# A change to a kernel

A Trainium2 kernel in raw Bass. Each change is traced through the code before it is run; then its result is given, and at the end why.

## The inputs

From the reference program:

~~~python
D_MODEL = 1024
BATCH = 1
SEQ = 512
DEPTH = 2
DEC_BATCH = 8
DEC_SEQ = 4
PAST_LEN = 256
PAGE_SIZE = 128
HEAD_DIM = 64
N_HEADS_A = 6
N_KV_A = 2
N_HEADS_B = 6
N_IDX_HEADS = 4
IDX_DIM = 64
TOPK_MAX = 256
POOL_WINDOWS = (2, 4, 8, 16)
N_POOL_GROUPS = 4
POOL_GROUP_DIM = 64
POOL_STATE = 15
WIDTH_A = N_HEADS_A * HEAD_DIM
WIDTH_KV_A = N_KV_A * HEAD_DIM
WIDTH_B = N_HEADS_B * HEAD_DIM
WIDTH_C = N_POOL_GROUPS * POOL_GROUP_DIM
MIX_WIDTH = WIDTH_A + WIDTH_B + WIDTH_C
IN_SPLITS = (WIDTH_A, WIDTH_KV_A, WIDTH_KV_A, N_IDX_HEADS * IDX_DIM, IDX_DIM, N_IDX_HEADS, WIDTH_B, WIDTH_B, WIDTH_B, WIDTH_C)
IN_WIDTH = sum(IN_SPLITS)
D_FF = 2816
CONV_WIDTH = 3
PLE_DIM = 256
ROPE_THETA = 10000.0
Q_BLOCK = 128
EPS = 1e-6
kernel_name = 'hybrid_dsa_stickbreak_pool_decoder_step'
~~~

The reference program's inputs, by name, type and shape:

~~~text
x_prompt: float32 [1, 512, 1024]
x_sample: float32 [8, 4, 1024]
cache_a_k: float32 [2, 20, 128, 2, 64]
cache_a_v: float32 [2, 20, 128, 2, 64]
cache_idx_k: float32 [2, 20, 128, 64]
cache_b_k: float32 [2, 20, 128, 6, 64]
cache_b_v: float32 [2, 20, 128, 6, 64]
state_pool: float32 [2, 8, 15, 256]
state_conv: float32 [2, 8, 2, 2816]
page_table: int32 [8, 2]
p_prompt: float32 [2, 1, 512, 256]
p_sample: float32 [2, 8, 4, 256]
g_attn: float32 [2, 1024]
w_in: float32 [2, 1024, 2372]
g_q_a: float32 [2, 64]
g_k_a: float32 [2, 64]
w_pool: float32 [2, 4, 64, 64]
pool_scale: float32 [2, 256]
w_out: float32 [2, 1024, 1024]
g_ffn: float32 [2, 1024]
w_up: float32 [2, 1024, 5632]
conv_w: float32 [2, 3, 2816]
conv_b: float32 [2, 2816]
w_down: float32 [2, 2816, 1024]
g_ple: float32 [2, 1024]
w_ple_gate: float32 [2, 1024, 1024]
w_ple_proj: float32 [2, 256, 1024]
~~~

## The kernel

This version passes the check below. Parts that the changes do not touch are left out, as marked.

~~~python
from contextlib import ExitStack
import concourse.bass as bass
import numpy as np
from concourse import mybir
F32 = mybir.dt.float32
F32R = mybir.dt.float32r
BF16 = mybir.dt.bfloat16
I32 = mybir.dt.int32
ALU = mybir.AluOpType
ACT = mybir.ActivationFunctionType
AX = mybir.AxisListType
P = 128
D = 1024
KD = D // P
LAYERS = 2
TP = 512
NB = 8
NS = 4
TS = NB * NS
T = TP + TS
HALF = T // 2
# ... lines 22 to 25 left out
HD = 64
DFF = 2816
KF = DFF // P
PLE = 256
EPS = 1e-6
TOKW = [P, P, P, P, TS]
TILES = len(TOKW)
# ... lines 33 to 35 left out
U_IN, U_U, U_OUT, U_UP, U_DOWN, U_PROJ, U_GATE = 0, 20, 22, 30, 74, 98, 100
UNITS = 108
RAW, SPLIT = 4, 2
DOWN_K = [8, 8, 6]
TOPK_P, TOPK_S = 128, 65
MASKED = -3.0e38
TAKEN = -3.4e38
CUT = -3.2e38
PADDED = -3.1e38
NEG = -1.0e30
KEYS_S = PAST + TS
ROUNDS = TOPK_P // 8
# ... lines 48 to 54 stand in the diff
NV = 114
F_QA, F_KA, F_QI, F_KI, F_QB, F_KB = 0, 3, 4, 6, 7, 10
CH_BLOCKS = [(F_QA, 4), (F_QI, 3), (F_QB, 3), (F_KB, 3)]
def shape_constants():
    p, c = np.arange(P)[:, None], np.arange(P)[None, :]
    a = np.zeros((P, NC), np.float32)
# ... lines 61 to 67 stand in the diff
    for m in range(2):
# ... lines 69 to 95 left out
    def step(self):
        self.n += 1
        return 1
    def value(self, n=None):
        return self.base + (self.n if n is None else n)
def build(nc, t_in, t_out):
    ctx = ExitStack()
    with ctx:
# ... lines 104 to 111 left out
        con = sb("con", [P, NC])
# ... lines 113 to 117 left out
        a_tmp = sb("a_tmp", [P, 2, T])
        r_all = sb("r_all", [P, T])
        att = ExitStack()
        featT = sb("featT", [P, 13, T], F32, att)
        V = sb("V", [P, TILES, 512], F32, att)
        dcon = sb("dcon", [P, ND], F32, att)
        wi = sb("wi", [P, TILES, 4], F32, att)
        part = ExitStack()
        score = sb("score", [P, 2, TP], F32, part)
        relu_s = sb("relu_s", [P, 2, TP], F32, part)
        bias_p = sb("bias_p", [P, 3, TP], BF16, part)
# ... lines 129 to 131 left out
        m8 = sb("m8", [P, 8], F32, part)
# ... lines 133 to 140 left out
        u_tok = sb("u_tok", [P, 512], F32, part)
        stage = ExitStack()
        x_tok = sb("x_tok", [P, TILES, 512], F32, stage)
        r_tok = sb("r_tok", [P, TILES, 512], F32, stage)
        t1 = sb("t1", [P, 512], F32, stage)
        t2 = sb("t2", [P, 512], F32, stage)
        gains = sb("gains", [P, 2, HD], F32, stage)
        hstat = sb("hstat", [P, TILES, 8], F32, stage)
# ... lines 149 to 191 left out
        p_tok = sb("p_tok", [P, TILES, PLE], F32, ple)
        pH = sb("pH", [P, 2, T], F32R, ple)
        pL = sb("pL", [P, 2, T], F32R, ple)
        projT = sb("projT", [P, KD, T], F32, ple)
# ... lines 196 to 201 left out
        ps = ctx.enter_context(nc.psum_tensor("ps", [P, 8, 512], F32))
        per_layer = {}
        def sg(name, per=1):
            s = ctx.enter_context(nc.semaphore(name))
            per_layer[s.name] = per
            return s
# ... lines 208 to 212 left out
        w_hi, w_lo, w_used = sg("w_hi", UNITS), sg("w_lo", UNITS), sg("w_used", UNITS)
# ... lines 214 to 225 stand in the diff
        ph_tr, ph_ev, u_zero = sg("ph_tr", 1), sg("ph_ev", 1), sg("u_zero", 1)
        u_cp = sg("u_cp", 1)
        uo_tr, uo_ev, uo_out = sg("uo_tr", 1), sg("uo_ev", 1), sg("uo_out", 32)
# ... lines 229 to 231 left out
        i_mm, i_relu, i_sc, i_diag, sel_ok = sg("i_mm", 12), sg("i_relu", 12), sg("i_sc", 12), sg("i_diag", 3), sg("sel_ok", 3)
# ... lines 233 to 245 left out
        v_mul, f_hi, f_lo, g_keep = sg("v_mul", KF), sg("f_hi", KF), sg("f_lo", KF), sg("g_keep", KF)
        p_ld, pp_tr, pp_hi, pp_lo = sg("p_ld", 32), sg("pp_tr", 1), sg("pp_hi", 3), sg("pp_lo", 3)
        pr_mm, pr_ev, gt_sig = sg("pr_mm", 6), sg("pr_ev", 8), sg("gt_sig", 8)
        kp_tr, kp_ev, kp_out = sg("kp_tr", 6), sg("kp_ev", 6), sg("kp_out", 32)
# ... lines 250 to 262 stand in the diff
        def halves(ap2):
            return ap2.rearrange("p (h n) -> p h n", h=2)
        def psh(b):
            return ps[:, b:b + 2, 0:HALF]
# ... lines 267 to 282 left out
        def bz(h, i, c0=0, n=None):
# ... lines 284 to 296 left out
                def at(s, n):
                    return l * per_layer[s.name] + n
# ... lines 299 to 406 left out
        def _(pool):
            with pool.Fori(0, LAYERS) as l:
                L = bass.ds(l, 1)
                def at(s, n):
                    return l * per_layer[s.name] + n
                def store(name, t, inner, src, landed):
                    if t < 4:
                        to = t_out[name + "_p"][L, 0, P * t:P * t + P].rearrange(f"o p {inner} -> (o p) {'(n d)' if inner == 'n d' else 'd'}")
                    else:
                        to = t_out[name + "_s"][L].rearrange(f"o b s {inner} -> (o b s) {'(n d)' if inner == 'n d' else 'd'}")
                    pool.dma_start(to, src[0:TOKW[t]]).then_inc(landed, 16)
# ... lines 418 to 424 left out
                for t in range(TILES):
                    pool.wait_ge(p_ev, at(p_ev, 5 + t + 1))
                    hold(pool)
                    store("a_v", t, "n d", V[:, t, 0:128], kv_out)
# ... lines 429 to 466 stand in the diff
                hold(pool)
                pool.wait_ge(uo_out, at(uo_out, 32))
# ... lines 469 to 500 left out
        def _(act):
            with act.Fori(0, LAYERS) as l:
                steps = Steps(l, ACT_STEPS)
                def at(s, n):
                    return l * per_layer[s.name] + n
                def copy(out, in_, scale=1.0):
                    return act.activation(out, in_, ACT.Copy, scale=scale)
                def split(u, i=0, per_turn=0):
                    n = u + i * per_turn
                    act.wait_ge(w_ld[u % RAW], at(w_ld[u % RAW], (per_turn // RAW * 16) * i + ld_value(u)))
                    act.wait_ge(w_used, at(w_used, n + 1))
                    cols = unit_cols(u)
                    for a, b in cols:
                        ins = copy(w_H[u % SPLIT][:, a:b], w_raw[u % RAW][:, a:b])
                    ins.then_inc(w_hi, 1)
                def square(n, slot, h, turn=0, reused=True):
                    act.wait_ge(h_new, at(h_new, turn + n + 1))
# ... lines 518 to 528 stand in the diff
                copy(vecT[:, :], ps[:, 0, 0:NV]).then_inc(vec_ev, 1)
                split(0)
                split(1)
                for k in range(KD):
# ... lines 533 to 541 stand in the diff
# ... lines 542 to 545 left out
# ... lines 546 to 551 stand in the diff
                    for t in range(TILES):
# ... lines 553 to 568 left out
                        elif c == 3:
                            act.wait_ge(t_mm, at(t_mm, 10 + t + 1))
                            copy(r_tok[0:n, t, 0:384], src[:, 0:384]).then_inc(plain_ok, 1)
                        else:
                            copy(V[0:n, t, 128:512], src[:, 0:384]).then_inc(p_ev, 1)
# ... lines 574 to 580 stand in the diff
                ins.then_inc(ph_ev, 1)
                for m in range(2):
                    act.wait_ge(w_used, at(w_used, U_U + m + SPLIT + 1))
                    b = U_BANK[m]
                    copy(u_p[:, m, 15:15 + HALF], ps[:, b[0], 0:HALF])
# ... lines 586 to 599 stand in the diff
                        blk = Lb[:, h % 2, BOFF[i]:BOFF[i] + BN[i]]
                        act.wait_ge(b_min, at(b_min, 4 * h + i + 1))
                        act.activation(blk, blk, ACT.Exp).then_inc(act_step, steps.step())
                    for i in range(4):
# ... lines 604 to 610 stand in the diff
# ... lines 611 to 613 left out
                    for i in range(4):
                        act.activation(Ab[:, BOFF[i]:BOFF[i] + BN[i]], bz(h, i), ACT.Exp).then_inc(b_exp, 1)
                    if h + 2 < 6:
                        softplus(h + 2)
# ... lines 618 to 625 stand in the diff
                        W = P * (t + 1)
# ... lines 627 to 680 left out
                for n in range(2):
                    copy(aH[:, 3 * n:3 * n + 3, TP:T], ps[:, 3 * n, 0:96].rearrange("p (j q) -> p j q", q=TS)).then_inc(d_hi, 1)
                for m in range(KD):
# ... lines 684 to 692 stand in the diff
                    act.wait_ge(w_used, at(w_used, 2 * f + U_UP + SPLIT + 1))
                    act.wait_ge(g_pre, at(g_pre, f + 1))
                    copy(G[:, slot, 2:2 + HALF], ps[:, b, 0:HALF])
# ... lines 696 to 711 left out
                with act.Fori(0, 2) as i:
                    for j in range(12):
                        split(U_DOWN + j + 2, i, 12)
                        if j % 3 == 2:
                            square(2 * KD + j // 3, j // 3 % 2, hT[:, bass.ds(4 * i + j // 3, 1), :].rearrange("p o n -> p (o n)"), 4 * i)
                root(2)
                act.wait_ge(pp_tr, at(pp_tr, 1))
# ... lines 719 to 729 stand in the diff
                        m = 4 * q + mm
                        if mm < 3:
# ... lines 732 to 741 stand in the diff
                    act.wait_ge(w_used, at(w_used, U_GATE + m + SPLIT + 1))
                    if m >= 2:
                        act.wait_ge(h_new, at(h_new, 3 * KD + m - 1))
# ... lines 745 to 747 left out
        def _(dve):
# ... lines 749 to 764 left out
            with dve.Fori(0, LAYERS) as l:
                steps = Steps(l, DVE_STEPS)
                def at(s, n):
                    return l * per_layer[s.name] + n
                def split(u, i=0, per_turn=0):
                    dve.wait_ge(w_hi, at(w_hi, u + i * per_turn + 1))
                    for a, b in unit_cols(u):
                        ins = dve.tensor_tensor(w_L[u % SPLIT][:, a:b], w_raw[u % RAW][:, a:b],
                                                w_H[u % SPLIT][:, a:b].bitcast(F32), ALU.subtract)
# ... lines 774 to 785 stand in the diff
                            dve.wait_ge(a_lo, at(a_lo, 8 * i + k - 1))
                        dve.scalar_tensor_tensor(a_tmp[:, k % 2, :], hT[:, k, :], vec((V_ATTN, V_FFN, V_PLE)[i] + k), r_all[:, :],
                                                 ALU.mult, ALU.mult).then_inc(a_t, 1)
                        if k >= 1:
                            dve.wait_ge(a_hi, at(a_hi, 8 * i + k))
                            lo(aL[:, k - 1, :], a_tmp[:, (k - 1) % 2, :], aH[:, k - 1, :]).then_inc(a_lo, 1)
                    dve.wait_ge(a_hi, at(a_hi, 8 * i + 8))
                    lo(aL[:, 7, :], a_tmp[:, 1, :], aH[:, 7, :]).then_inc(a_lo, 1)
                split(0)
                split(1)
                dve.wait_ge(vec_ev, at(vec_ev, 1))
                norm(0)
                dve.memset(hstat[:, :, :], 1.0).then_inc(hs_one, 1)
                dve.wait_ge(lay_ld, at(lay_ld, 6 * 16))
# ... lines 800 to 806 stand in the diff
                        total.then_inc(dve_step, steps.step())
                        dve.wait_ge(dve_step, steps.value())
# ... lines 809 to 840 left out
                def index(t):
                    n = TOKW[t]
                    dve.wait_ge(t_mm, at(t_mm, t + 1))
                    if t == 0:
# ... lines 845 to 852 stand in the diff
                        if c == 2:
                            for t in ((0,), (1,), (2,), (3, 4))[j]:
                                dve.wait_ge(p_ev, at(p_ev, 5 + t + 1))
                                index(t)
                        if j < 3:
                            split(4 * c + j + 2)
                    if c == 0:
                        dve.wait_ge(hs_one, at(hs_one, 1))
# ... lines 861 to 872 stand in the diff
                    ins = dve.tensor_copy(u_c[:, m, :].rearrange("p (b r) -> p b r", r=15), u_s[:, m, :, NS:])
                ins.then_inc(u_cp, 1)
# ... lines 875 to 906 stand in the diff
                        dve.tensor_scalar(Lb[:, h % 2, BOFF[i]:BOFF[i] + BN[i]], bz(h, i), 40.0, None, ALU.min).then_inc(b_min, 1)
                def soft_max0(h):
                    for i in range(4):
                        blk = Lb[:, h % 2, BOFF[i]:BOFF[i] + BN[i]]
# ... lines 911 to 933 stand in the diff
                    if m >= 2:
                        dve.wait_ge(q_exp, at(q_exp, m - 1))
                    dve.tensor_reduce(stat[:, m % 2, 0:1], ps[:, m % 2, 0:P * (t + 1)], AX.X, ALU.max).then_inc(dve_step, steps.step())
# ... lines 937 to 1084 left out
                with dve.Fori(0, 2) as i:
                    for j in range(4):
                        for q in range(3):
                            split(U_DOWN + 3 * j + q + 2, i, 12)
# ... lines 1089 to 1112 stand in the diff
                for m in range(KD):
                    if m + 2 < KD:
                        split(U_GATE + m + 2)
                    dve.wait_ge(gt_sig, at(gt_sig, m + 1))
# ... lines 1117 to 1124 stand in the diff
                dve.wait_ge(y_tr, i + 1)
                dve.tensor_copy(xy[0:n, t, 512 * b:512 * b + 512], ps[0:n, i % 8, :]).then_inc(y_ev, 1)
        @block.tensor
        def _(pe):
# ... lines 1129 to 1139 left out
            with pe.Fori(0, LAYERS) as l:
                def at(s, n):
                    return l * per_layer[s.name] + n
# ... lines 1143 to 1146 left out
                def dense(bank, u, blocks, xH, xL, first, last, c0=0, stride=P, norm_=None):
                    H, Lo = w_H[u % SPLIT], w_L[u % SPLIT]
                    for n, k in enumerate(blocks):
                        if norm_ is not None:
                            pe.wait_ge(a_lo, at(a_lo, 8 * norm_ + k + 1))
                        w = slice(c0 + stride * n, c0 + stride * n + P)
                        for half in range(2):
                            x = slice(HALF * half, HALF * half + HALF)
                            mm = tri_product(ps[:, bank + half, 0:HALF], H[:, w], Lo[:, w], xH[:, k, x], xL[:, k, x],
                                             first and n == 0, last and n == len(blocks) - 1)
# ... lines 1157 to 1164 stand in the diff
                for k in range(KD):
# ... lines 1166 to 1174 left out
                def turn(c, t):
# ... lines 1176 to 1178 left out
                    else:
# ... lines 1180 to 1192 stand in the diff
                        u = 4 * c + k // 2
# ... lines 1194 to 1198 left out
                        for t in range(TILES):
# ... lines 1200 to 1204 left out
                            mm = tri_product(ps[0:n, i % 7, 0:w], aH[:, k, tok], aL[:, k, tok], wh, wl, k == 0, k == KD - 1)
                            if k == KD - 1 and t < TILES - 1:
# ... lines 1207 to 1216 stand in the diff
                for m in range(2):
# ... lines 1218 to 1228 left out
                for m in range(2):
# ... lines 1230 to 1245 stand in the diff
                        pe.wait_ge(b_exp, at(b_exp, 4 * (h - 1)))
# ... lines 1247 to 1258 left out
                def b_out(h):
                    if h >= 1:
                        pe.wait_ge(b_lo, at(b_lo, h))
                    for i in range(4):
                        pe.wait_ge(b_exp, at(b_exp, 4 * h + i + 1))
# ... lines 1264 to 1270 stand in the diff
                for h in range(6):
                    b_out(h)
                    if h + 2 < 6:
# ... lines 1274 to 1281 stand in the diff
                    if m >= 2:
# ... lines 1283 to 1432 left out
                with pe.Fori(0, KF // 2) as i:
                    for j in range(4):
                        n = 4 * i + j
                        pe.wait_ge(w_lo, at(w_lo, RAW + U_UP + n + 1))
# ... lines 1437 to 1445 stand in the diff
                        for q in range(3):
                            u = U_DOWN + 3 * j + q
# ... lines 1448 to 1453 stand in the diff
                    square_sum(2, 3, 4 * i)
# ... lines 1455 to 1457 left out
                for t in range(TILES):
# ... lines 1459 to 1475 stand in the diff
                    for mm_ in range(4):
# ... lines 1477 to 1483 stand in the diff
# ... lines 1484 to 1486 left out
                    else:
# ... lines 1488 to 1501 stand in the diff
# ... lines 1502 to 1513 left out
    for kind, lead, rows in (("p", (LAYERS, 1), TP), ("s", (LAYERS, NB), NS)):
# ... lines 1515 to 1518 left out
def kernel(**inputs):
# ... lines 1520 to 1522 left out
    arrays, t_in, t_out = {}, {}, {}
    given = {name: np.ascontiguousarray(inputs[name]) for name in _INS}
    given["con"], given["dcon"] = shape_constants()
    for name, a in given.items():
        arrays[f"in_{name}"] = a
        t_in[name] = nc.dram_tensor(f"in_{name}", a.shape, mybir.dt.from_np(a.dtype), kind="ExternalInput").ap()
    for name, shape in _outputs():
        t_out[name] = nc.dram_tensor(f"out_{name}", shape, F32, kind="ExternalOutput").ap()
# ... lines 1531 to 1533 left out
~~~

## The check

Each version is built for the chip and then run in the instruction-level simulator with its race detector on. The run must end, and the outputs must be finite and agree with the reference within bounds. A version can fail by a data race, a semaphore race, a deadlock, NaN or inf, wrong values, a read of memory that it has not written, or a refusal by the build. The simulator fills memory that was never written with NaN and refuses most reads of bytes that still belong to an earlier tile. The race detector takes semaphore waits and drains, with what follows from them, as order. Queue order serves between TensorE's matmuls and transposes, except in the row-tile case below; on another engine it does not order a compute instruction's write after an earlier compute instruction's read, whatever the distance. It also counts as data races, when nothing orders them, two engines on one PSUM bank and 32-partition quadrant, reads included; two matmuls from different row tiles of one tiling mode into one bank and quadrant; and two Pool instructions in which different Q7 cores both read or both write the same 16 partitions, the cores being counted from each operand's start partition. A wait on an engine's compute instruction covers its earlier compute instructions. Most reads of SBUF or PSUM bytes last written under another tensor's name are refused, padding included.

## Change 1, to the kernel above

~~~diff
--- before.py
+++ after.py
@@ -48,7 +48,7 @@
 GROUP_K = (2, 3, 5, 6, 7)
 C_ID, C_NTRI, C_NONE, C_ONE, C_M01, C_BB, C_BA, C_INVW, C_INV16, C_EPS, C_1 = 0, 128, 256, 384, 512, 640, 768, 896, 898, 930, 931
 NC = 932
-ACT_STEPS, DVE_STEPS = 26, 222
+ACT_STEPS, DVE_STEPS = 30, 221
 D_COS, D_SIN, D_MA, D_MB, D_BB = 0, 320, 640, 928, 1120
 ND = 1152
 V_ATTN, V_FFN, V_PLE, V_CW, V_CB, V_PS = 0, 8, 16, 24, 90, 112
@@ -61,7 +61,7 @@
     a[:, C_ID:C_ID + P] = p == c
     a[:, C_NTRI:C_NTRI + P] = -(p >= c).astype(np.float32)
     a[:, C_NONE:C_NONE + P] = -1.0
-    a[:, C_ONE:C_ONE + P] = 1.0
+    a[:, C_ONE:C_ONE + P] = 1.0 / D
     a[:, C_M01:C_M01 + P] = p < c
     a[:, C_BB:C_BB + P] = np.where(p < c, 0.0, NEG)
     a[:, C_BA:C_BA + P] = np.where(c <= p, 0.0, NEG)
@@ -214,12 +214,12 @@
         vec_ld, vec_tr, vec_ev = sg("vec_ld", 6 * 16), sg("vec_tr", 1), sg("vec_ev", 1)
         lay_ld = sg("lay_ld", 6 * 16)
         h_new = sg("h_new", 24)
-        n_sq, n_ss, n_std, n_rec = sg("n_sq", 24), sg("n_ss", 24), sg("n_std", 3), sg("n_rec", 3)
+        n_sq, n_ss, n_rec = sg("n_sq", 24), sg("n_ss", 24), sg("n_rec", 3)
         a_t, a_hi, a_lo = sg("a_t", 24), sg("a_hi", 24), sg("a_lo", 24)
         p_mm, p_ev = sg("p_mm", 20), sg("p_ev", 15)
         rope_ok, plain_ok = sg("rope_ok", 10), sg("plain_ok", 10)
         hs_one = sg("hs_one", 1)
-        hs_ss, hs_std = sg("hs_ss", 1), sg("hs_std", 1)
+        hs_ss, hs_rec = sg("hs_ss", 1), sg("hs_rec", 1)
         t_mm, t_ev = sg("t_mm", 20), sg("t_ev", 20)
         ak_out, ix_out, bk_out, kv_out = sg("ak_out", 80), sg("ix_out", 80), sg("bk_out", 80), sg("kv_out", 160)
         u_ev = sg("u_ev", 2)
@@ -250,13 +250,15 @@
         dve_step, act_step = sg("dve_step", 0), sg("act_step", 0)
         held = sg("held", 0)
         ident = con[:, C_ID:C_ID + P]
-        ntri, nones, ones = con[:, C_NTRI:C_NTRI + P], con[:, C_NONE:C_NONE + P], con[:, C_ONE:C_ONE + P]
+        ntri, nones, mean = con[:, C_NTRI:C_NTRI + P], con[:, C_NONE:C_NONE + P], con[:, C_ONE:C_ONE + P]
         eps, one = con[:, C_EPS:C_EPS + 1], con[:, C_1:C_1 + 1]
         id_bf, bb_bf, ba_bf = con_bf[:, 0, :], con_bf[:, 1, :], con_bf[:, 2, :]
         def hold(eng):
             eng.sem_inc(held, 1)
-        DOWN_BANK = [0, 2, 4, 2]
-        KEEP_BANK = [3, 4, 5, 6, 7, 6]
+        DOWN_BANK = [0, 4, 6, 4]
+        SUM_BANK = [6, 6, 2]
+        PP_BANK, PROJ_BANK = [0, 1, 4], [0, 4, 6]
+        KEEP_BANK = [6, 7, 6, 7, 6, 7]
         U_BANK = [(4, 5), (6, 0)]
         def act_at(of, f):
             return of[:, bass.ds(f, 1), :].rearrange("p o n -> p (o n)")
@@ -429,38 +431,38 @@
                     pool.wait_ge(rope_ok, at(rope_ok, 5 + t + 1))
                     hold(pool)
                     store("idx_k", t, "d", r_tok[:, t, 256:320], ix_out)
-                for t in range(TILES):
-                    pool.wait_ge(plain_ok, at(plain_ok, 5 + t + 1))
-                    hold(pool)
-                    store("b_k", t, "n d", r_tok[:, t, 0:384], bk_out)
-                for t in range(TILES):
-                    pool.wait_ge(p_ev, at(p_ev, 10 + t + 1))
-                    hold(pool)
-                    store("b_v", t, "n d", V[:, t, 128:512], kv_out)
-                pool.wait_ge(uo_ev, at(uo_ev, 1))
-                hold(pool)
-                pool.dma_start(t_out["pool_s"][L].rearrange("o b r c -> (o b r) c"), u_tok[0:NB * 15, 0:256]).then_inc(uo_out, 16)
-                pool.dma_start(t_out["pool_p"][L, 0].rearrange("o r c -> (o r) c"), u_tok[0:15, 256:512]).then_inc(uo_out, 16)
                 def causal(t):
                     pool.wait_ge(i_sc, at(i_sc, 4 * t))
                     hold(pool)
                     blk = score[:, (t - 1) % 2, P * t:P * t + P]
                     pool.affine_select(out=blk, in_=blk, compare_op=ALU.is_ge, fill=MASKED, base=0,
                                        pattern=[[-1, P]], channel_multiplier=1).then_inc(i_diag, 1)
+                for t in range(TILES):
+                    pool.wait_ge(plain_ok, at(plain_ok, 5 + t + 1))
+                    hold(pool)
+                    store("b_k", t, "n d", r_tok[:, t, 0:384], bk_out)
+                causal(1)
+                for t in range(TILES):
+                    pool.wait_ge(p_ev, at(p_ev, 10 + t + 1))
+                    hold(pool)
+                    store("b_v", t, "n d", V[:, t, 128:512], kv_out)
+                causal(2)
+                pool.wait_ge(uo_ev, at(uo_ev, 1))
+                hold(pool)
+                pool.dma_start(t_out["pool_s"][L].rearrange("o b r c -> (o b r) c"), u_tok[0:NB * 15, 0:256]).then_inc(uo_out, 16)
+                pool.dma_start(t_out["pool_p"][L, 0].rearrange("o r c -> (o r) c"), u_tok[0:15, 256:512]).then_inc(uo_out, 16)
                 def diag(h):
                     for i in range(4):
                         pool.wait_ge(b_max, at(b_max, 4 * h + i + 1))
                         hold(pool)
                         blk = Lb[:, h % 2, BOFF[i]:BOFF[i] + P]
                         pool.tensor_tensor(blk, blk, con[:, C_M01:C_M01 + P], ALU.mult).then_inc(b_diag, 1)
-                causal(1)
+                causal(3)
                 diag(0)
                 diag(1)
                 for h in range(6):
                     if h + 2 < 6:
                         diag(h + 2)
-                    if h in (1, 3):
-                        causal(2 + h // 2)
                 pool.wait_ge(y_hi, at(y_hi, 2))
                 hold(pool)
                 pool.wait_ge(y_lo, at(y_lo, 2))
@@ -518,11 +520,15 @@
                     if reused:
                         act.wait_ge(n_ss, at(n_ss, turn + n - 1))
                     act.activation(a_tmp[:, slot, :], h, ACT.Square).then_inc(n_sq, 1)
+                def inverse(out, mean_sq, scale=1.0):
+                    act.activation(out, mean_sq, ACT.Ln, bias=eps, scale=scale).then_inc(act_step, steps.step())
+                    act.wait_ge(act_step, steps.value())
+                    return act.activation(out, out, ACT.Exp, scale=-0.5)
                 def root(i):
                     act.wait_ge(n_ss, at(n_ss, 8 * i + 8))
-                    act.activation(halves(r_all[:, :]), psh(6), ACT.Sqrt, bias=eps, scale=1.0 / D).then_inc(n_std, 1)
-                def normed_hi(i):
-                    for k in range(KD):
+                    inverse(halves(r_all[:, :]), psh(SUM_BANK[i])).then_inc(n_rec, 1)
+                def normed_hi(i, k0=0, k1=KD):
+                    for k in range(k0, k1):
                         act.wait_ge(a_t, at(a_t, 8 * i + k + 1))
                         copy(aH[:, k, :], a_tmp[:, k % 2, :]).then_inc(a_hi, 1)
                 act.wait_ge(vec_tr, at(vec_tr, 1))
@@ -533,9 +539,19 @@
                     square(k, k % 2, hT[:, k, :], reused=k >= 2)
                 root(0)
                 normed_hi(0)
+                def relu(t, e0, e1):
+                    for e in range(e0, e1):
+                        n = 4 * (t - 1) + e
+                        act.wait_ge(i_mm, at(i_mm, n + 1))
+                        if n >= 2:
+                            act.wait_ge(i_sc, at(i_sc, n - 1))
+                        act.activation(relu_s[:, n % 2, 0:P * (t + 1)], ps[:, 7, 0:P * (t + 1)], ACT.Relu,
+                                       scale=0.125).then_inc(i_relu, 1)
                 for c in range(5):
                     for j in range(4):
                         u = 4 * c + j
+                        if c >= 3 and j in (0, 2):
+                            relu(c - 2, j, 2 if j == 0 else 3)
                         if c >= 1:
                             for t in range(TILES):
                                 if GROUP_K[t] // 2 != j:
@@ -546,6 +562,8 @@
                                 out = featT[:, f0:f0 + nb, P * t:P * t + n]
                                 in_ = ps[:, 7, 0:nb * P].rearrange("p (b q) -> p b q", q=P)[:, :, 0:n]
                                 copy(out, in_, 0.125 if c == 3 else 1.0).then_inc(t_ev, 1)
+                        if c >= 3 and j == 3:
+                            relu(c - 2, 3, 4)
                         if j < 3:
                             split(u + 2)
                     width = CHUNK[c][1] - CHUNK[c][0]
@@ -574,7 +592,7 @@
                     split(4 * c + 5)
                     if c == 0:
                         act.wait_ge(hs_ss, at(hs_ss, 1))
-                        act.activation(hstat[:, :, :], hstat[:, :, :], ACT.Sqrt, bias=eps, scale=1.0 / HD).then_inc(hs_std, 1)
+                        inverse(hstat[:, :, :], hstat[:, :, :]).then_inc(hs_rec, 1)
                 act.wait_ge(ph_tr, at(ph_tr, 1))
                 for m in range(2):
                     ins = copy(u_s[:, m, :, 0:15], ps[:, 7, 128 * m:128 * m + 120].rearrange("p (b r) -> p b r", r=15))
@@ -586,14 +604,6 @@
                     copy(u_p[:, m, 15 + HALF:15 + TP], ps[:, b[1], 0:TP - HALF])
                     copy(u_s[:, m, :, 15:19], ps[:, b[1], TP - HALF:HALF].rearrange("p (b s) -> p b s", s=NS)).then_inc(u_ev, 1)
                     split(U_U + m + 2)
-                def relu(t, e0, e1):
-                    for e in range(e0, e1):
-                        n = 4 * (t - 1) + e
-                        act.wait_ge(i_mm, at(i_mm, n + 1))
-                        if n >= 2:
-                            act.wait_ge(i_sc, at(i_sc, n - 1))
-                        act.activation(relu_s[:, n % 2, 0:P * (t + 1)], ps[:, 7, 0:P * (t + 1)], ACT.Relu,
-                                       scale=0.125).then_inc(i_relu, 1)
                 def softplus(h):
                     first = steps.n
                     for i in range(4):
@@ -604,7 +614,7 @@
                         blk = Lb[:, h % 2, BOFF[i]:BOFF[i] + BN[i]]
                         act.wait_ge(act_step, steps.value(first + i + 1))
                         act.activation(blk, blk, ACT.Ln, bias=one).then_inc(b_ln, 1)
-                relu(1, 0, 4)
+                relu(3, 0, 4)
                 softplus(0)
                 softplus(1)
                 for h in range(6):
@@ -618,8 +628,6 @@
                     half = slice(HD * (h % 2), HD * (h % 2) + HD)
                     act.wait_ge(b_o, at(b_o, h + 1))
                     copy(aH[half, 3 + h // 2, 0:TP], ps[half, 6, :]).then_inc(b_hi, 1)
-                    if h < 4:
-                        relu(2 + h // 2, 2 * (h % 2), 2 * (h % 2) + 2)
                 for m in range(25):
                     if m < 24:
                         t = m // 6
@@ -684,9 +692,9 @@
                     split(U_OUT + m + 2)
                     square(KD + m, m % 2, hT[:, m, :])
                 root(1)
-                normed_hi(1)
                 act.wait_ge(st_tr, at(st_tr, 1))
                 copy(stT[:, :, :], ps[:, 5, 0:KF * 2 * NB].rearrange("p (f b) -> p f b", b=2 * NB)).then_inc(st_ev, 1)
+                normed_hi(1)
                 def ffn(slot, f, k, uo, i=0, per_turn=0):
                     split(U_UP + uo + 2, i, per_turn)
                     b = 4 * slot
@@ -719,11 +727,11 @@
                 for b in range(3):
                     nt = 2 if b < 2 else 1
                     n = nt * P if b < 2 else TS
-                    src = ps[:, b, 0:nt * 256].rearrange("p (t k q) -> p k t q", k=2, q=P)
+                    src = ps[:, PP_BANK[b], 0:nt * 256].rearrange("p (t k q) -> p k t q", k=2, q=P)
                     if b < 2:
                         ins = copy(pH[:, :, 256 * b:256 * b + 256].rearrange("p k (t q) -> p k t q", q=P), src)
                     else:
-                        ins = copy(pH[:, :, TP:T], ps[:, b, 0:256].rearrange("p (k q) -> p k q", q=P)[:, :, 0:TS])
+                        ins = copy(pH[:, :, TP:T], ps[:, PP_BANK[b], 0:256].rearrange("p (k q) -> p k q", q=P)[:, :, 0:TS])
                     ins.then_inc(pp_hi, 1)
                 for q in range(2):
                     for mm in range(4):
@@ -732,10 +740,9 @@
                             act.wait_ge(pr_mm, at(pr_mm, 3 * q + mm + 1))
                         else:
                             act.wait_ge(w_used, at(w_used, U_PROJ + q + SPLIT + 1))
-                        copy(halves(projT[:, m, :]), psh(2 * (m % 3))).then_inc(pr_ev, 1)
+                        copy(halves(projT[:, m, :]), psh(PROJ_BANK[m % 3])).then_inc(pr_ev, 1)
+                        normed_hi(2, m, m + 1)
                     split(U_PROJ + q + 2)
-                    if q == 0:
-                        normed_hi(2)
                 for m in range(KD):
                     if m + 2 < KD:
                         split(U_GATE + m + 2)
@@ -774,12 +781,7 @@
                     ins.then_inc(w_lo, 1)
                 def lo(out, full, hi):
                     return dve.tensor_tensor(out, full, hi.bitcast(F32), ALU.subtract)
-                def inverse(i):
-                    dve.wait_ge(n_std, at(n_std, i + 1))
-                    dve.reciprocal(r_all[:, :], r_all[:, :]).then_inc(n_rec, 1)
                 def norm(i):
-                    if i < 2:
-                        inverse(i)
                     dve.wait_ge(n_rec, at(n_rec, i + 1))
                     for k in range(KD):
                         if k >= 2:
@@ -800,7 +802,7 @@
                 def head_squares(t):
                     n = TOKW[t]
                     dve.wait_ge(p_ev, at(p_ev, t + 1))
-                    dve.tensor_tensor(t1[0:n, :], x_tok[0:n, t, :], x_tok[0:n, t, :], ALU.mult).then_inc(dve_step, steps.step())
+                    dve.scalar_tensor_tensor(t1[0:n, :], x_tok[0:n, t, :], 1.0 / HD, x_tok[0:n, t, :], ALU.mult, ALU.mult).then_inc(dve_step, steps.step())
                     dve.wait_ge(dve_step, steps.value())
                     total = dve.tensor_reduce(hstat[0:n, t, :], t1[0:n, :].rearrange("p (h d) -> p h d", d=HD), AX.X, ALU.add)
                     if t < TILES - 1:
@@ -845,8 +847,40 @@
                         dve.wait_ge(ak_out, at(ak_out, 5 * 16))
                     dve.tensor_scalar(wi[0:n, t, :], x_tok[0:n, t, 320:324], 0.5, None, ALU.mult)
                     rotate(t, 5, [(r_tok[0:n, t, 0:320], 0, 320, False), (r_tok[0:n, t, 320:384], 256, 320, False)])
+                def weigh(t, e0, e1):
+                    W = P * (t + 1)
+                    sc = score[:, (t - 1) % 2, 0:W]
+                    for e in range(e0, e1):
+                        n = 4 * (t - 1) + e
+                        dve.wait_ge(i_relu, at(i_relu, n + 1))
+                        if e == 0:
+                            ins = dve.tensor_scalar(sc, relu_s[:, n % 2, 0:W], wi[:, t, 0:1], None, ALU.mult)
+                        else:
+                            dve.wait_ge(i_sc, at(i_sc, n))
+                            ins = dve.scalar_tensor_tensor(sc, relu_s[:, n % 2, 0:W], wi[:, t, e:e + 1], sc, ALU.mult, ALU.add)
+                        ins.then_inc(i_sc, 1)
+                def select(t, r0, r1):
+                    sc = score[:, (t - 1) % 2, 0:P * (t + 1)]
+                    if r0 == r1:
+                        return
+                    if r0 == 0:
+                        dve.wait_ge(i_diag, at(i_diag, t))
+                    hold(dve)
+                    for _ in range(r0, r1):
+                        dve.max(m8[:, :], sc).then_inc(dve_step, steps.step())
+                        dve.wait_ge(dve_step, steps.value())
+                        hold(dve)
+                        dve.match_replace(sc, m8[:, :], sc, TAKEN).then_inc(dve_step, steps.step())
+                        dve.wait_ge(dve_step, steps.value())
+                        hold(dve)
+                    if r1 == ROUNDS:
+                        dve.tensor_scalar(bias_p[:, t - 1, 0:P * (t + 1)], sc, CUT, NEG, ALU.is_gt, ALU.mult).then_inc(sel_ok, 1)
                 for c in range(5):
                     for j in range(4):
+                        if c >= 3 and j in (0, 2):
+                            weigh(c - 2, j, 2 if j == 0 else 3)
+                        if c == 4 and j >= 1:
+                            select(1, 4 * (j - 1), 4 * j)
                         if c == 1:
                             for t in ((0,), (1,), (2,), (3, 4))[j]:
                                 qk(t)
@@ -861,12 +895,15 @@
                         for t in range(TILES):
                             head_squares(t)
                     split(4 * c + 5)
+                    if c >= 3:
+                        weigh(c - 2, 3, 4)
                     if c == 0:
-                        dve.wait_ge(hs_std, at(hs_std, 1))
-                        dve.reciprocal(hstat[:, :, :], hstat[:, :, :]).then_inc(dve_step, steps.step())
-                        dve.wait_ge(dve_step, steps.value())
+                        dve.wait_ge(hs_rec, at(hs_rec, 1))
+                select(1, 12, 16)
                 split(U_OUT)
+                select(2, 0, 4)
                 split(U_OUT + 1)
+                select(2, 4, 8)
                 dve.wait_ge(u_ev, at(u_ev, 2))
                 dve.wait_ge(ph_ev, at(ph_ev, 1))
                 for m in range(2):
@@ -875,32 +912,6 @@
                 dve.wait_ge(uo_tr, at(uo_tr, 1))
                 dve.tensor_copy(u_tok[0:NB * 15, 0:256], ps[0:NB * 15, 7, 0:256])
                 dve.tensor_copy(u_tok[0:15, 256:512], ps[0:15, 7, 256:512]).then_inc(uo_ev, 1)
-                def weigh(t, e0, e1):
-                    W = P * (t + 1)
-                    sc = score[:, (t - 1) % 2, 0:W]
-                    for e in range(e0, e1):
-                        n = 4 * (t - 1) + e
-                        dve.wait_ge(i_relu, at(i_relu, n + 1))
-                        if e == 0:
-                            ins = dve.tensor_scalar(sc, relu_s[:, n % 2, 0:W], wi[:, t, 0:1], None, ALU.mult)
-                        else:
-                            dve.wait_ge(i_sc, at(i_sc, n))
-                            ins = dve.scalar_tensor_tensor(sc, relu_s[:, n % 2, 0:W], wi[:, t, e:e + 1], sc, ALU.mult, ALU.add)
-                        ins.then_inc(i_sc, 1)
-                def select(t, r0, r1):
-                    sc = score[:, (t - 1) % 2, 0:P * (t + 1)]
-                    if r0 == 0:
-                        dve.wait_ge(i_diag, at(i_diag, t))
-                    hold(dve)
-                    for _ in range(r0, r1):
-                        dve.max(m8[:, :], sc).then_inc(dve_step, steps.step())
-                        dve.wait_ge(dve_step, steps.value())
-                        hold(dve)
-                        dve.match_replace(sc, m8[:, :], sc, TAKEN).then_inc(dve_step, steps.step())
-                        dve.wait_ge(dve_step, steps.value())
-                        hold(dve)
-                    if r1 == ROUNDS:
-                        dve.tensor_scalar(bias_p[:, t - 1, 0:P * (t + 1)], sc, CUT, NEG, ALU.is_gt, ALU.mult).then_inc(sel_ok, 1)
                 def clamp(h):
                     dve.wait_ge(b_z, at(b_z, h + 1))
                     for i in range(4):
@@ -911,23 +922,22 @@
                         dve.wait_ge(b_ln, at(b_ln, 4 * h + i + 1))
                         dve.tensor_tensor(blk, blk, bz(h, i), ALU.max).then_inc(b_max, 1)
                 dve.wait_ge(bk_out, at(bk_out, 5 * 16))
-                weigh(1, 0, 4)
+                weigh(3, 0, 4)
                 for h in range(2):
                     clamp(h)
                     soft_max0(h)
                 for h in range(6):
-                    t, r = 1 + h // 2, 8 * (h % 2)
+                    t, r = (2, 8) if h == 0 else (3, 4 * h - 4)
+                    step = 0 if h == 5 else 4 if h == 0 else 2
                     if h + 2 < 6:
                         clamp(h + 2)
-                    select(t, r, r + 4)
+                    select(t, r, r + step)
                     if h + 2 < 6:
                         soft_max0(h + 2)
                     half = slice(HD * (h % 2), HD * (h % 2) + HD)
                     dve.wait_ge(b_hi, at(b_hi, h + 1))
                     lo(aL[half, 3 + h // 2, 0:TP], ps[half, 6, :], aH[half, 3 + h // 2, 0:TP]).then_inc(b_lo, 1)
-                    if h < 4:
-                        weigh(2 + h // 2, 2 * (h % 2), 2 * (h % 2) + 2)
-                    select(t, r + 4, r + 8)
+                    select(t, r + step, r + 2 * step)
                 def row_max(m):
                     t = m // 6
                     dve.wait_ge(q_mm, at(q_mm, m + 1))
@@ -1089,24 +1099,21 @@
                         dve.wait_ge(w_used, at(w_used, 12 * i + U_DOWN + 3 * j + 2 + SPLIT + 1))
                         h = hT[:, bass.ds(4 * i + j, 1), :].rearrange("p o (h n) -> p (o h) n", h=2)
                         dve.tensor_tensor(h, h, psh(DOWN_BANK[j]), ALU.add).then_inc(h_new, 1)
-                inverse(2)
                 for b in range(3):
                     dve.wait_ge(pp_hi, at(pp_hi, b + 1))
                     if b < 2:
                         q = slice(256 * b, 256 * b + 256)
                         for k in range(2):
                             ins = lo(pL[:, k, q].rearrange("p (t q) -> p t q", q=P),
-                                     ps[:, b, :].rearrange("p (t k q) -> p k t q", k=2, q=P)[:, k],
+                                     ps[:, PP_BANK[b], :].rearrange("p (t k q) -> p k t q", k=2, q=P)[:, k],
                                      pH[:, k, q].rearrange("p (t q) -> p t q", q=P))
                     else:
-                        ins = lo(pL[:, :, TP:T], ps[:, b, 0:256].rearrange("p (k q) -> p k q", q=P)[:, :, 0:TS], pH[:, :, TP:T])
+                        ins = lo(pL[:, :, TP:T], ps[:, PP_BANK[b], 0:256].rearrange("p (k q) -> p k q", q=P)[:, :, 0:TS], pH[:, :, TP:T])
                     ins.then_inc(pp_lo, 1)
                 def keep_out(b):
                     dve.wait_ge(kp_tr, at(kp_tr, b + 1))
                     w = 512 if b < 5 else 256
                     dve.tensor_copy(keep_tok[:, 512 * b:512 * b + w], ps[0:18, KEEP_BANK[b], 0:w]).then_inc(kp_ev, 1)
-                for b in range(3):
-                    keep_out(b)
                 split(U_PROJ + 2)
                 norm(2)
                 split(U_PROJ + 3)
@@ -1117,8 +1124,8 @@
                     dve.tensor_tensor(sig[:, m % 2, :], sig[:, m % 2, :], projT[:, m, :], ALU.mult).then_inc(dve_step, steps.step())
                     dve.wait_ge(dve_step, steps.value())
                     dve.tensor_tensor(hT[:, m, :], hT[:, m, :], sig[:, m % 2, :], ALU.add).then_inc(h_new, 1)
-                    if m < 3:
-                        keep_out(3 + m)
+                    if m < 6:
+                        keep_out(m)
                 assert steps.n == DVE_STEPS, steps.n
             for i in range(2 * TILES):
                 t, b, n = i // 2, i % 2, TOKW[i // 2]
@@ -1157,8 +1164,9 @@
                     return mm
                 def square_sum(i, k, turn=0, start=False):
                     pe.wait_ge(n_sq, at(n_sq, turn + 8 * i + k + 1))
-                    pe.matmul(ps[:, 6, 0:HALF], ones, a_tmp[:, k % 2, 0:HALF], start=start, stop=True, skip_group_check=True)
-                    pe.matmul(ps[:, 7, 0:HALF], ones, a_tmp[:, k % 2, HALF:T], start=start, stop=True, skip_group_check=True).then_inc(n_ss, 1)
+                    b = SUM_BANK[i]
+                    pe.matmul(ps[:, b, 0:HALF], mean, a_tmp[:, k % 2, 0:HALF], start=start, stop=True, skip_group_check=True)
+                    pe.matmul(ps[:, b + 1, 0:HALF], mean, a_tmp[:, k % 2, HALF:T], start=start, stop=True, skip_group_check=True).then_inc(n_ss, 1)
                 pe.wait_ge(vec_ld, at(vec_ld, 6 * 16))
                 pe.wait_ge(h_new, at(h_new, KD))
                 pe.transpose(ps[:, 0, 0:NV], vec_raw[0:NV, :], ident[0:NV, 0:NV]).then_inc(vec_tr, 1)
@@ -1180,13 +1188,29 @@
                         pe.wait_ge(plain_ok, at(plain_ok, 5 * (c - 2) + t + 1))
                     if g >= 1:
                         pe.wait_ge(t_ev, at(t_ev, g))
-                    else:
+                    if c >= 2 and t in (0, 2) or g == 15:
+                        hold(pe)
+                        pe.wait_ge(i_relu, at(i_relu, 4 * (c - 2) + {0: 2, 2: 3}[t]))
+                    if g == 0:
                         pe.wait_ge(n_rec, at(n_rec, 1))
                     if t == TILES - 1:
                         hold(pe)
                     for b in range(CH_BLOCKS[c][1]):
                         mm = pe.transpose(ps[:, 7, P * b:P * b + n], r_tok[0:n, t, P * b:P * b + P], ident[0:n, 0:n])
                     mm.then_inc(t_mm, 1)
+                def index(t, e):
+                    if t == 3:
+                        if e == 0:
+                            pe.wait_ge(uo_ev, at(uo_ev, 1))
+                        else:
+                            pe.wait_ge(i_relu, at(i_relu, 8 + e))
+                    elif e == 1:
+                        pe.wait_ge(i_relu, at(i_relu, 4 * (t - 1) + 1))
+                    else:
+                        pe.wait_ge(t_ev, at(t_ev, 5 * (t + 1) + {0: 0, 2: 2, 3: 5}[e]))
+                    rows = slice(HD * (e % 2), HD * (e % 2) + HD)
+                    pe.matmul(ps[:, 7, 0:P * (t + 1)], featT[rows, F_QI + e // 2, P * t:P * t + P], featT[rows, F_KI, 0:P * (t + 1)],
+                              start=True, stop=True).then_inc(i_mm, 1)
                 for c in range(5):
                     w = CHUNK[c][1] - CHUNK[c][0]
                     for k in range(KD):
@@ -1207,10 +1231,15 @@
                                 mm.then_inc(p_mm, 1)
                         if k % 2:
                             mm.then_inc(w_used, 1)
+                        if c >= 3 and k in (0, 1, 4):
+                            index(c - 2, (0, 1, 4).index(k))
                         if c >= 1 and k in GROUP_K:
                             turn(c - 1, GROUP_K.index(k))
+                        if c >= 3 and k == KD - 1:
+                            index(c - 2, 3)
                 pe.wait_ge(lay_ld, at(lay_ld, 6 * 16))
                 pe.wait_ge(t_ev, at(t_ev, 20))
+                pe.wait_ge(i_relu, at(i_relu, 8))
                 for m in range(2):
                     mm = pe.transpose(ps[:, 7, P * m:P * m + 120], pst_tok[0:120, P * m:P * m + P], ident[0:120, 0:120])
                 mm.then_inc(ph_tr, 1)
@@ -1230,16 +1259,6 @@
                     pe.transpose(ps[0:120, 7, P * m:P * m + P], u_c[:, m, :], ident)
                     mm = pe.transpose(ps[0:15, 7, 256 + P * m:256 + P * m + P], u_p[:, m, TP:TP + 15], ident)
                 mm.then_inc(uo_tr, 1)
-                def index(t, e0, e1):
-                    for e in range(e0, e1):
-                        n = 4 * (t - 1) + e
-                        if n == 0:
-                            pe.wait_ge(uo_ev, at(uo_ev, 1))
-                        else:
-                            pe.wait_ge(i_relu, at(i_relu, n))
-                        rows = slice(HD * (e % 2), HD * (e % 2) + HD)
-                        pe.matmul(ps[:, 7, 0:P * (t + 1)], featT[rows, F_QI + e // 2, P * t:P * t + P], featT[rows, F_KI, 0:P * (t + 1)],
-                                  start=True, stop=True).then_inc(i_mm, 1)
                 def logits(h):
                     rows = slice(HD * (h % 2), HD * (h % 2) + HD)
                     if h >= 2:
@@ -1264,7 +1283,8 @@
                         mm = pe.matmul(ps[HD * (h % 2):HD * (h % 2) + HD, 6, P * i:TP], V[:, i, P + HD * h:P + HD * h + HD],
                                        Ab[:, BOFF[i]:BOFF[i] + BN[i]], start=i == 0, stop=i == 3, skip_group_check=True)
                     mm.then_inc(b_o, 1)
-                index(1, 0, 4)
+                for e in range(4):
+                    index(3, e)
                 logits(0)
                 logits(1)
                 remainders(0)
@@ -1274,8 +1294,6 @@
                         logits(h + 2)
                     if h + 1 < 6:
                         remainders(h + 1)
-                    if h < 4:
-                        index(2 + h // 2, 2 * (h % 2), 2 * (h % 2) + 2)
                 def a_logits(m):
                     t, n, j = m // 6, m % 6 // 3, m % 3
                     rows, W = slice(HD * n, HD * n + HD), P * (t + 1)
@@ -1437,9 +1455,9 @@
                         if j % 2 == 0:
                             pe.wait_ge(v_mul, at(v_mul, 2 * i + j // 2 + 1))
                         dense(2 * j, j, range(KD), aH, aL, True, True, norm_=1 if j == 0 else None).then_inc(w_used, 1)
-                pe.wait_ge(f_lo, at(f_lo, KF))
+                pe.wait_ge(v_mul, at(v_mul, KF - 2 + 3))
                 hold(pe)
-                for b in range(6, 8):
+                for b in range(2, 4):
                     pe.matmul(ps[:, b, 0:HALF], con_bf[:, 3, :], con_bf[:, :, :].rearrange("p a n -> p (a n)")[:, 0:HALF], start=True, stop=True)
                 with pe.Fori(0, 2) as i:
                     for j in range(4):
@@ -1448,6 +1466,9 @@
                             pe.wait_ge(w_lo, at(w_lo, i * 12 + RAW + u + 1))
                             if q == 0:
                                 pe.wait_ge(h_new, at(h_new, 4 * i + 2 * KD + j - 1))
+                            if j == 0:
+                                hold(pe)
+                                pe.wait_ge(f_lo, at(f_lo, 8 * q + DOWN_K[q]))
                             dense(DOWN_BANK[j], u, range(8 * q, 8 * q + DOWN_K[q]), actH, actL, q == 0, q == 2).then_inc(w_used, 1)
                             if q == 0 and j >= 1:
                                 square_sum(2, j - 1, 4 * i)
@@ -1459,17 +1480,14 @@
                     n = TOKW[t]
                     for k in range(2):
                         c = 256 * (t % 2) + P * k
-                        mm = pe.transpose(ps[:, t // 2, c:c + n], p_tok[0:n, t, P * k:P * k + P], ident[0:n, 0:n])
+                        mm = pe.transpose(ps[:, PP_BANK[t // 2], c:c + n], p_tok[0:n, t, P * k:P * k + P], ident[0:n, 0:n])
                 mm.then_inc(pp_tr, 1)
                 pe.wait_ge(g_keep, at(g_keep, KF))
                 def keep_turn(b):
                     for f in range(4 * b, min(4 * b + 4, KF)):
                         mm = pe.transpose(ps[0:18, KEEP_BANK[b], P * (f % 4):P * (f % 4) + P], keepT[:, f, :], ident)
                     mm.then_inc(kp_tr, 1)
-                for b in range(3):
-                    keep_turn(b)
                 pe.wait_ge(pp_lo, at(pp_lo, 3))
-                pe.wait_ge(kp_ev, at(kp_ev, 3))
                 for q in range(2):
                     u = U_PROJ + q
                     pe.wait_ge(w_lo, at(w_lo, RAW + u + 1))
@@ -1477,7 +1495,7 @@
                         m = 4 * q + mm_
                         if m >= 3:
                             pe.wait_ge(pr_ev, at(pr_ev, m - 2))
-                        mm = dense(2 * (m % 3), u, range(2), pH, pL, True, True, c0=P * mm_, stride=512)
+                        mm = dense(PROJ_BANK[m % 3], u, range(2), pH, pL, True, True, c0=P * mm_, stride=512)
                         mm.then_inc((w_used if mm_ == 3 else pr_mm), 1)
                 for m in range(KD):
                     u = U_GATE + m
@@ -1488,14 +1506,11 @@
                         hold(pe)
                         pe.wait_ge(pr_ev, at(pr_ev, 8))
                     dense(2 * (m % 3), u, range(KD), aH, aL, True, True, norm_=2 if m == 0 else None).then_inc(w_used, 1)
-                    if m < 3:
-                        if m == 2:
-                            pe.wait_ge(kp_ev, at(kp_ev, 4))
+                    if m < 6:
+                        if m >= 2:
+                            pe.wait_ge(kp_ev, at(kp_ev, m - 1))
                             hold(pe)
-                        elif m == 0:
-                            pe.wait_ge(n_std, at(n_std, 3))
-                            hold(pe)
-                        keep_turn(3 + m)
+                        keep_turn(m)
             pe.wait_ge(h_new, KD + LAYERS * per_layer[h_new.name])
             for i in range(2 * TILES):
                 t, b, n = i // 2, i % 2, TOKW[i // 2]
~~~

### Trace

1. The diff, hunk by hunk.
 - ACT_STEPS 26→30, DVE_STEPS 222→221. Constant block `C_ONE` 1.0→1/D, renamed `mean`.
 - `n_std` removed; `hs_std` becomes `hs_rec`.
 - Bank maps: DOWN_BANK [0,4,6,4], SUM_BANK [6,6,2], PP_BANK [0,1,4], PROJ_BANK [0,4,6], KEEP_BANK alternating 6 and 7.
 - Pool: `causal` calls move among the stores.
 - ACT: `inverse` (Ln, then Exp with scale -0.5) replaces Sqrt; `normed_hi` takes a range; `relu` moves into the chunk loop; stT copy goes before `normed_hi(1)`; the projT loop calls `normed_hi(2, m, m + 1)`.
 - DVE: reciprocals removed; `weigh` and `select` move earlier; `keep_out` moves into the gate loop.
 - PE: `index` moves into the chunk loop on bank 7; sums use SUM_BANK; the down projection waits `v_mul` and then `f_lo` piecewise; keep turns move to the gate loop.

2. Step counts. ACT adds one `act_step` per `inverse`: three roots plus hstat, so 26+4 = 30. DVE drops the hstat reciprocal's step: 221. Select rounds: t=1 takes 4+4+4+4; t=2 takes 4+4, then 4+4 at h=0; t=3 takes 2+2 at h=1..4. At h=5, r=16 and step=0, so r0==r1 returns at once. That is 16 rounds each, so both constants agree.

3. The arithmetic. exp(-0.5·ln(x+eps)) is the reciprocal root. The mean of squares now comes from `mean` = 1/D and from the factor `1.0 / HD` in `head_squares`; hstat padding is 1.0 from the memset, so Ln sees a positive number. The wait on `act_step` orders Exp after Ln. Values hold.

4. Bank 7 in the chunk loop. At c=3, k=0, `index(1,0)` waits `t_ev` 10, which chunks 1 and 2 supplied. At k=1, e=1 waits `i_relu` 1. `turn(2,0)` at k=2 waits `i_relu` 2. e=2 at k=4 waits `t_ev` 12, turns 0 and 1 of that group. `turn(2,2)` at k=5 waits `i_relu` 3. e=3 after k=7 waits `t_ev` 15. Does `index(2,0)` at c=4, also waiting only `t_ev` 15, overwrite e=3's bank before relu reads it? Direct waits do not cover it. The c=4, k=0 products in banks `i % 7` with i=20..24 reuse banks of i=13..17, among them chunk 3's tiles 0 to 2, which ACT evacuates after `relu(c - 2, 3, 4)`. The PE wait for that evacuation is in left-out lines; if present, as reuse demands, it closes this.

5. Can ACT and DVE meet in the chunk loop? ACT at c=3, j=0 waits `i_mm` 1 and 2; PE supplies these at k=0,1 from unit 12, split in chunk 2. DVE's weigh for e=0,1 follows i_relu. ACT's e=2 needs `i_sc` 1, issued by that weigh. Unit 14 is split after j=0, and PE needs it only at k=4. No cycle appears.

6. Pool. `causal(1)` waits `i_sc` 4, produced at the end of chunk 3; DVE first needs `i_diag` at c=4, j=1. The preceding stores wait `plain_ok` 10, whose ACT copies need `t_mm` 11..15, issued within chunk 3. Closed.

7. Down projection. The wait `KF - 2 + 3` = 23 exceeds KF=22. The passing loop waits `2 * i + j // 2 + 1` = f+1 before reusing the slot of f-2, which implies two starting counts; 23 then means f=20 finished, slot 0, banks 0 to 3. So banks 2 and 3 may be zeroed and bank 0 started. `f_lo` reaches 22 at q=2 of j=0, before j=1 enters bank 4. For i=1, j=1 the wait is h_new 2·8+4+0 = 20, blocks 0..3 added, so bank 4 is free. `square_sum(2, 3, 4)` waits the square that follows h_new 24, so banks 0, 1, 4 are free for the PP transposes.

8. The projection tail, ACT order. For q=0, mm=0: wait `pr_mm`, copy projT, `pr_ev`, then `normed_hi(2, 0, 1)`, that is `act.wait_ge(a_t, at(a_t, 8 * i + k + 1))` = 17. Only after mm=0..3 comes `split(U_PROJ + q + 2)` = split(100). In the old order the four copies came first, then split(100), and only then `normed_hi(2)`.

9. The same stretch on DVE: the `pp_lo` subtractions, then `split(U_PROJ + 2)` = split(100), then `norm(2)`, then `split(U_PROJ + 3)`. DVE's split opens with `dve.wait_ge(w_hi, at(w_hi, u + i * per_turn + 1))` = 101. The instructions that raise `a_t` to 17 and beyond are the scalar_tensor_tensor lines inside `norm(2)`, after that wait.

10. Can `w_hi` already stand at 101? ACT raises it once per split in unit order. The down loop's last split is U_DOWN + 11 + 2 + 12 = 99, so the count is 100 after unit 99. A starting count above zero would let DVE subtract w_H before ACT writes it, so the wait stands for unit 100 itself. Unit 100 is split by ACT only in the q=0 trip's tail.

11. Can `a_t` reach 17 some other way? It is incremented only in `norm`, eight per call; norm(0) and norm(1) give 16. In layer 0, ACT waits for 17 from DVE, and DVE waits for w_hi 101 from ACT. Each engine's queue is in order (the Trainium skill's PSUM page calls ScalarE and VectorE queues strict FIFO), so neither later instruction can be issued past the wait. PE meanwhile runs the remaining projections until it needs pr_ev and then stops. The cycle is complete.

12. Remaining places. KEEP_BANK 6/7 turns come after the pr_ev 8 wait, and each `keep_turn` from m=2 waits `kp_ev` m-1, freeing its bank. Gate m=1 in banks 2 and 3 follows a_lo, hence n_rec and the root's read. Neither is reached.

13. Weighing. The bank-7 question of step 4 is only a possible race with a likely closing wait. The wait cycle between ACT's `normed_hi(2, 0, 1)` and DVE's `split(U_PROJ + 2)` holds on every schedule in the first layer. The forecast is a hang.

Verdict before the run: it deadlocks (chance of passing: 3 in 100).

### Result

The version deadlocked.

~~~text
DeadlockException: Deadlock detected!
simulate(): machine quiescent with 57 timeline(s) still parked — deadlock:
  core 0 I-1663: parked on SemWait { wait: SyncWait { sync_type: semaphore, id: 114, ant_name: Some("w_lo"), wait_mode: sem_ge_reg, wait_value: None, wait_reg: Some("SP_tmp_1660") }, receive_overhead_ns: 0 }
  core 0 I-2147: parked on SemWait { wait: SyncWait { sync_type: semaphore, id: 230, ant_name: Some("kp_ev"), wait_mode: sem_ge_reg, wait_value: None, wait_reg: Some("Pool_tmp_2144") }, receive_overhead_ns: 8 }
  core 0 I-3597: parked on SemWait { wait: SyncWait { sync_type: semaphore, id: 124, ant_name: Some("a_t"), wait_mode: sem_ge_reg, wait_value: None, wait_reg: Some("Activation_tmp_2792") }, receive_overhead_ns: 8 }
  core 0 I-5827: parked on SemWait { wait: SyncWait { sync_type: semaphore, id: 113, ant_name: Some("w_hi"), wait_mode: sem_ge_reg, wait_value: None, wait_reg: Some("DVE_tmp_5824") }, receive_overhead_ns: 7 }
[cut]
~~~

## Trying a fix

Steps 8 to 11 found it: I-3597 is Activation parked on `a_t`, I-5827 DVE parked on `w_hi`. DVE must run `norm(2)` before `split(U_PROJ + 2)`. Swapping these keeps the interleaved `normed_hi(2, m, m + 1)`, which undoing on Activation would lose. The message is cut.

~~~diff
--- before.py
+++ after.py
@@ -1115,6 +1115,6 @@
                     w = 512 if b < 5 else 256
                     dve.tensor_copy(keep_tok[:, 512 * b:512 * b + w], ps[0:18, KEEP_BANK[b], 0:w]).then_inc(kp_ev, 1)
+                norm(2)
                 split(U_PROJ + 2)
-                norm(2)
                 split(U_PROJ + 3)
                 for m in range(KD):
~~~

`norm(2)` now needs only `n_rec` and the `a_hi` copies, which ACT supplies between projection copies. Units 98 and 99 are already split, so PE feeds those copies, and units 100 and 101 are needed first by the gate. No count changes. The remaining risk is a race in the moved bank-7 work or keep turns, possibly hidden by the deadlock and partly resting on left-out lines; a pass seems likely. Chance of passing: 83 in 100.

The patched version passed the check.

The run confirms that the wait cycle is gone and that nothing hid behind it in the check; the patched version was not run on a chip. The swap cures the fault. "Must" is too strong: the split may stand inside `norm(2)`, once `a_t` has reached 20. "Only" omits `dve.wait_ge(a_lo, at(a_lo, 8 * i + k - 1))`, DVE's own count. Given up is that earlier place for DVE's unit-100 split.

## Why change 1 failed

The code gives the rule: two in-order queues must not each wait for an increment that stands behind the other's wait. Before the change ACT made four copies, then split unit 100, then ran `normed_hi(2)`, so DVE's early split was safe. A chip would hang too: the Trainium skill's page on debugging hangs lists unsatisfiable waits as a cause, and these queues are in order. Chip: not run.

The trace in hindsight. The forecast of a hang was right, and steps 8 to 11 decided it and hold. Recounts: 74+11+2+12 = 99, so `w_hi` stands at 100 after the down loop; two `norm` calls give `a_t` 16; steps 30 and 221 agree; `KF - 2 + 3` is 23. Step 4 rested on left-out lines for the evacuation wait, and step 7 on the starting count of `v_mul`. The patched version, which keeps those lines, finished without a reported race. The layer in step 11 is not in the message.

To carry over. When a wait on another engine is added or moved earlier, in a loop or outside one, list what the waiting engine issues after it, and check whether the other engine waits for any of it, directly or through a third engine, before producing the awaited count.
